# A change to a kernel

A Trainium2 kernel in raw Bass. Each change is traced through the code before it is run; then its result is given, and at the end why.

## The inputs

From the reference program:

~~~python
D_MODEL = 1024
BATCH = 1
SEQ = 2048
DEPTH = 1
GRID_W = 64
CTX_LEN = 256
DN_HEADS = 4
DN_HEAD_DIM = 128
DN_WIDTH = DN_HEADS * DN_HEAD_DIM
DN_CHUNK = 64
DN_CONV_W = 3
HY_WIDTH = 256
HY_BANDS = 16
HY_EMB = 1 + 2 * HY_BANDS
HY_ORDER = 64
HY_CONV_W = 3
HY_TARGET = 1e-2
HY_FAST = 0.3
HY_SLOW = 1.5
SC_WIDTH = 256
SC_CONV_W = 3
N_BRANCH = 3
A_COLS = 4 * DN_WIDTH + 4 * DN_HEADS
B_OFF = A_COLS
C_OFF = B_OFF + 3 * HY_WIDTH
G_OFF = C_OFF + 3 * SC_WIDTH
N_IN = G_OFF + N_BRANCH * D_MODEL
N_EXPERTS = 16
CAPACITY_FACTOR = 2
EXPERT_FF = 768
NORM_EPS = 1e-6
kernel_name = "hybrid_deltanet_hyena_shortconv_ecmoe_diffusion"
~~~

The reference program's inputs, by name, type and shape:

~~~text
x: float32 [1, 2048, 1024]
c: float32 [1, 1024]
ctx: float32 [1, 256, 1024]
c_ctx: float32 [1024]
ada_w: float32 [1, 1024, 6144]
ada_b: float32 [1, 6144]
norm1_g: float32 [1, 1024]
norm2_g: float32 [1, 1024]
w_in: float32 [1, 1024, 6672]
dn_conv_w: float32 [1, 3, 1536]
dn_a_log: float32 [1, 2, 4]
dn_dt_bias: float32 [1, 2, 4]
dn_norm_g: float32 [1, 128]
hy_conv_w: float32 [1, 3, 768]
hy_conv_b: float32 [1, 768]
hy_w1: float32 [1, 33, 64]
hy_b1: float32 [1, 64]
hy_w2: float32 [1, 64, 64]
hy_b2: float32 [1, 64]
hy_w3: float32 [1, 64, 512]
hy_freq: float32 [1, 64]
hy_d_bias: float32 [1, 256]
sc_conv_w: float32 [1, 3, 256]
w_branch_a: float32 [1, 512, 1024]
w_branch_b: float32 [1, 256, 1024]
w_branch_c: float32 [1, 256, 1024]
w_out: float32 [1, 1024, 1024]
router_w: float32 [1, 1024, 16]
exp_w_gate: float32 [1, 16, 1024, 768]
exp_w_up: float32 [1, 16, 1024, 768]
exp_w_down: float32 [1, 16, 768, 1024]
final_norm_g: float32 [1024]
~~~

## The kernel

This version passes the check below. Parts that the changes do not touch are left out, as marked.

~~~python
import math
from contextlib import ExitStack
import numpy as np
import concourse.bass as bass
from concourse import mybir
F32 = mybir.dt.float32
U32 = mybir.dt.uint32
ALU = mybir.AluOpType
ACT = mybir.ActivationFunctionType
AXX = mybir.AxisListType.X
ds = bass.ds
P = 128
D = 1024
KD = D // P
SEQ, CTX = 2048, 256
TOK = CTX + SEQ
TW = 512
NT = SEQ // TW
# ... lines 19 to 22 left out
HW = 256
# ... lines 24 to 28 left out
FN = 64
FK = FN // 2 + 1
FR = SEQ // FN
NE, CAP, FF = 16, 256, 768
FT = FF // P
# ... lines 34 to 37 left out
R_HYW, R_HYB, R_SCW, R_HYD, R_DNW, R_MLP = 41, 59, 65, 71, 73, 109
N_ROWS = 112
def shape_tables():
# ... lines 41 to 57 left out
    k2 = np.arange(FN)
# ... lines 59 to 82 left out
    win = np.exp(-t[:, None] * deltas)
# ... lines 84 to 88 left out
def build(nc, A, out, stop=99):
    scr = lambda name, shape: nc.dram_tensor(name, shape, F32).ap()
    sz_d = scr("sz_d", (16, P, HEADS, P))
    kT_d, qT_d, kN_d, vN_d = [scr(n, (NCH, P, HEADS, P)) for n in ("kT_d", "qT_d", "kN_d", "vN_d")]
    o_d = [scr(n, (NCH, P, HEADS, P)) for n in ("of_d", "ob_d")]
    z_d, y_d = scr("z_d", (SEQ, HW)), scr("y_d", (SEQ, HW))
    h_d = scr("h_d", (SEQ, 2 * HW))
# ... lines 96 to 102 stand in the diff
            used.append(nc.alloc_semaphore(name))
            return used[-1]
        def recycle():
# ... lines 106 to 108 left out
        def sbt(stack, name, shape, dt=F32):
            return stack.enter_context(nc.sbuf_tensor(name, shape, dt))
        PS = [top.enter_context(nc.psum_tensor(f"bank{i}", [P, 512], F32)) for i in range(8)]
        settled = top.enter_context(nc.semaphore("settled"))
        def plainly(eng):
            eng.sem_inc(settled, 1)
# ... lines 115 to 117 left out
        cols = sbt(top, "cols", [P, N_ROWS])
        modb = sbt(top, "modb", [P, 4, D])
        sh1 = sbt(top, "sh1", [P, KD, 2])
        gain1 = sbt(top, "gain1", [P, KD, 2])
        with ExitStack() as st:
            rows = sbt(st, "rows", [P, P])
            small = sbt(st, "small", [P, 16])
            csil = sbt(st, "csil", [P, 2, KD])
# ... lines 126 to 137 stand in the diff
                    sp.dma_start(eye[:, :], A["t_eye"]).then_inc(rows_in, 16)
                    sp.wait_ge(rows_zero, 2)
                    k8 = lambda v: v.rearrange("(k p) -> k p", p=P)
                    parts = [(R_C, k8(A["c"][0, :])), (R_CC, k8(A["c_ctx"])), (R_ADAB, k8(A["ada_b"][0, 0:2 * D])),
# ... lines 142 to 149 left out
                    for r, name in enumerate(("hy_freq", "hy_b1", "hy_b2")):
                        sp.dma_start(rows[R_MLP + r:R_MLP + r + 1, 0:64], A[name]).then_inc(rows_in, 16)
                    sp.dma_start(modb[:, :, :].rearrange("p a b -> p (a b)"),
                                 A["ada_b"][:, 2 * D:6 * D].to_broadcast([P, 4 * D])).then_inc(bcast_in, 16)
                    sp.dma_start(n2g[:, :], A["norm2_g"].to_broadcast([P, D])).then_inc(bcast_in, 16)
                    with sp.Fori(0, 6) as i:
                        for b in range(2):
# ... lines 157 to 177 stand in the diff
                    def link(ins):
                        n[0] += 1
                        ins.then_inc(v_chain, 1)
# ... lines 181 to 183 left out
                    dve.tensor_copy(cols[:, :], PS[0][:, 0:N_ROWS]).then_inc(cols_ok, 1)
                    dve.tensor_scalar_max(small[:, :], PS[0][:, 0:16], CLAMP).then_inc(cols_ok, 1)
                    dve.wait_ge(sil_e, 1)
                    link(dve.tensor_scalar_add(small[:, :], small[:, :], 1.0))
                    link(dve.reciprocal(small[:, :], small[:, :]))
                    link(dve.tensor_tensor(csil[:, :, :].rearrange("p a b -> p (a b)"), small[:, :], cols[:, 0:16], ALU.mult))
# ... lines 190 to 200 stand in the diff
                    bias = cols[:, R_ADAB:R_ADAB + 16].unsqueeze(2).to_broadcast([P, 16, 2])
                    n1 = cols[:, R_N1:R_N1 + KD].unsqueeze(2).to_broadcast([P, KD, 2])
                    link(dve.tensor_tensor(sh1[:, :, :], m1[:, 0:8, :], bias[:, 0:8, :], ALU.add))
                    link(dve.tensor_tensor(gain1[:, :, :], m1[:, 8:16, :], bias[:, 8:16, :], ALU.add))
                    link(dve.scalar_tensor_tensor(gain1[:, :, :], gain1[:, :, :], 1.0, n1, ALU.add, ALU.mult))
                @block.tensor
                def _(pe):
# ... lines 208 to 210 left out
                    with pe.Fori(0, 2) as i:
                        for b in range(2):
                            pe.wait_ge(ada_in[b], i * 16 + 16)
                            for m in range(4):
                                for k in range(KD):
                                    last = pe.matmul(PS[1][:, ds(i * 16 + b * 8 + m * 2, 2)],
                                                     ada[:, b, k, m * P:(m + 1) * P], csil[:, :, k],
                                                     start=(k == 0), stop=(k == KD - 1))
                                    if m == 3 and k == KD - 1:
# ... lines 220 to 236 stand in the diff
        PH = top.enter_context(ExitStack())
        hT = sbt(PH, "hT", [P, KD, TOK])
        with ExitStack() as st:
            xb = sbt(st, "xb", [P, 2, 4, D])
# ... lines 241 to 245 left out
            with nc.Block() as block:
                @block.sync
                def _(sp):
                    sp.dma_start(xb[:, 1, 0:2, :], A["ctx"][0].rearrange("(j p) c -> p j c", p=P)).then_inc(x_in[1], 16)
                    with sp.Fori(0, 2) as i:
                        for b in range(2):
                            sp.wait_ge(x_free, i * 2 + b + 1)
                            sp.dma_start(xb[:, b, :, :], A["x"][0, ds(i * 1024 + b * 512, 512), :]
                                         .rearrange("(j p) c -> p j c", p=P)).then_inc(x_in[b], 16)
                @block.scalar
                def _(act):
                    def group(b, tiles, g, loads):
                        act.wait_ge(x_in[b], loads)
                        act.wait_ge(xn_ok, g + 1)
                        for j in range(tiles):
                            act.activation(sq[:, j, :], xb[:, b, j, :], ACT.Square,
                                           accum_out=ss[:, b, j:j + 1]).then_inc(ss_ok, 1)
# ... lines 263 to 342 left out
                def _(sp):
                    with sp.Fori(0, HEADS) as h:
                        for kind in range(4):
                            sp.wait_ge(w_free, h * 4 + kind + 1)
                            sp.dma_start(wq[:, kind, :, :], A["w_in"][0, :, ds(h * P + kind * DNW, P)]
                                         .rearrange("(k p) c -> p k c", p=P)).then_inc(w_in_ok[kind], 16)
# ... lines 349 to 534 left out
                def _(sp):
                    sp.dma_start(wg[:, :, :], A["w_in"][0, :, 4 * DNW:A_COLS].rearrange("(k p) c -> p k c", p=P)).then_inc(gw_in, 16)
                    sp.dma_start(dtb[:, :], A["dn_dt_bias"].rearrange("a d h -> a (d h)").to_broadcast([P, 8])).then_inc(gw_in, 16)
                    sp.dma_start(alog[:, :], A["dn_a_log"].rearrange("a d h -> a (d h)").to_broadcast([P, 8])).then_inc(gw_in, 16)
                    sp.dma_start(tri[:, :, :], A["t_tri"]).then_inc(gw_in, 16)
# ... lines 540 to 610 left out
        with ExitStack() as st:
# ... lines 612 to 618 left out
            at_ok, n_ok, nb_ok, off_ok, tt0_ok = sem("at_ok"), sem("n_ok"), sem("nb_ok"), sem("off_ok"), sem("tt0_ok")
# ... lines 620 to 629 left out
            def at(it, l, q):
                return it * 4 * NL + (4 * l + q + 1)
# ... lines 632 to 638 left out
            with nc.Block() as block:
                @block.sync
                def _(sp):
                    def load(it, q, ahead):
                        c = chunk(it, q, ahead)
                        for buf, src in ((kT, kT_d), (qT, qT_d), (kN, kN_d), (vN, vN_d)):
                            sp.dma_start(buf[:, q, :, :], src[ds(c, 1), :, :, :].rearrange("a p h t -> p (a h) t")).then_inc(ld[q], 16)
# ... lines 646 to 766 left out
                def _(dve):
# ... lines 768 to 772 left out
                    with dve.Fori(0, STEPS // 2) as it:
# ... lines 774 to 791 left out
                        for s in range(2):
# ... lines 793 to 803 left out
                            for q in qs:
# ... lines 805 to 807 left out
                                dve.tensor_tensor(S[:, d], S[:, d], b4(4 * d + 3), ALU.add).then_inc(s_ok, 1)
                                dve.wait_ge(o1_ok, it * 4 + q + 1)
                                dve.tensor_tensor(O[:, q], O[:, q], b4(4 * d), ALU.add).then_inc(o_ok, 1)
                                dve.sem_inc(item_free[q], 1)
        if stop == 5:
# ... lines 813 to 888 stand in the diff
        yaT = sbt(yst, "yaT", [P, HEADS, SEQ])
        zT = yaT[:, 0:2, :]
        with ExitStack() as st:
# ... lines 892 to 900 left out
            with nc.Block() as block:
                @block.sync
                def _(sp):
                    with sp.Fori(0, 2) as h:
                        for kind in range(6):
                            sp.wait_ge(w_free, h * 6 + kind + 1)
                            sp.dma_start(wh[:, kind, :, :], A["w_in"][0, :, ds(h * P + (B_OFF + kind * HW), P)]
                                         .rearrange("(k p) c -> p k c", p=P)).then_inc(w_ok[kind], 16)
# ... lines 909 to 931 left out
                def _(act):
# ... lines 933 to 935 left out
                    with act.Fori(0, 2) as h:
                        for u, (kind, n) in enumerate(kinds):
# ... lines 938 to 948 left out
                            if kind < 3:
# ... lines 950 to 953 left out
                                dst = (x0T[:, ds(h, 1), sl].rearrange("p a t -> p (a t)"), x1s[:, sl], tmp[:, n % 2, :])[kind]
# ... lines 955 to 971 left out
                def _(pool):
                    pool.sem_inc(zc_ok, 2)
                    with pool.Fori(0, 2) as h:
                        for n in range(NT):
                            pool.wait_ge(z_ok, h * NT + n + 1)
                            plainly(pool)
                            pool.tensor_copy(zT[:, ds(h, 1), n * TW:(n + 1) * TW].rearrange("p a t -> p (a t)"),
                                             tmp[:, n % 2, :]).then_inc(zc_ok, 1)
                @block.vector
                def _(dve):
# ... lines 982 to 984 left out
                    with dve.Fori(0, 2) as h:
                        for u, (kind, n) in enumerate(kinds):
# ... lines 987 to 1003 left out
                            else:
                                dst = (x0T[:, ds(h, 1), sl].rearrange("p a t -> p (a t)"), x1s[:, sl], tmp[:, n % 2, :])[kind]
# ... lines 1006 to 1023 left out
        NB = 4
# ... lines 1025 to 1034 left out
                def _(sp):
                    with sp.Fori(0, NBLK // 2) as i:
                        for b in range(2):
                            blk = ds(i * 2 * NB + b * NB, NB)
                            sp.wait_ge(b_free, i * 2 + b + 1)
                            sp.dma_start(zb[:, b], z_d.rearrange("(a n) c -> a n c", n=FN)[:, blk, :]).then_inc(b_in[b], 16)
                            sp.dma_start(hb[:, b], h_d.rearrange("(a n) c -> a n c", n=FN)[:, blk, :]).then_inc(b_in[b], 16)
                            sp.dma_start(fw[:, b], A["t_fa"][:, blk, :]).then_inc(b_in[b], 16)
# ... lines 1043 to 1103 left out
                def _(sp):
                    sp.dma_start(gm[:, :, :], A["t_g"]).then_inc(g_in, 16)
                    def body(n, b, k):
                        sp.wait_ge(s_free, n + 1)
                        for s in range(3):
                            for r in range(2):
                                sp.dma_start(sp_in[r * FN:(r + 1) * FN, b, s], fa_d[s, r, ds(k, 3), :, :].rearrange("k n c -> n k c")).then_inc(s_in[b], 16)
                    blocks(sp, body)
# ... lines 1112 to 1174 left out
                def _(pool):
                    def body(n, b, k):
                        for v in range(2):
                            pool.wait_ge(sp_pr, n * 4 + v * 2 + 5)
                            pool.tensor_tensor(yp[:, v, 0, :], yp[:, v, 0, :], yp[:, v, 1, :], ALU.add).then_inc(sp_y, 1)
                    blocks(pool, body)
# ... lines 1181 to 1224 left out
                def _(act):
                    with act.Fori(0, NBLK // 2) as i:
                        for b in range(2):
                            act.wait_ge(d_ev, i * NB + b * (NB // 2) + NB // 2 + 4)
                            act.dma_start(y_d.rearrange("(a n) c -> a n c", n=FN)[:, ds(i * 2 * NB + b * NB, NB), :], ys[:, b]).then_inc(d_st[b], 16)
                    for b in range(2):
                        act.wait_ge(d_st[b], 16 * (NBLK // 2 + 1))
# ... lines 1232 to 1234 left out
        TILES = SEQ // P
# ... lines 1236 to 1324 left out
        with ExitStack() as st:
# ... lines 1326 to 1333 left out
            with nc.Block() as block:
                @block.sync
                def _(sp):
                    for b in range(2):
                        sp.sem_inc(mg_st[b], 16)
                    def load(m, b):
                        for j in range(3):
                            sp.dma_start(gw[:, b, j], A["w_in"][0, :, ds(m * P + (G_OFF + j * D), P)].rearrange("(k p) c -> p k c", p=P)).then_inc(m_in[b], 16)
                        for name, at, k in (("w_branch_a", 0, 4), ("w_branch_b", 4, 2), ("w_branch_c", 6, 2)):
                            sp.dma_start(bw[:, b, at:at + k], A[name][0, :, ds(m * P, P)].rearrange("(k p) c -> p k c", p=P)).then_inc(m_in[b], 16)
# ... lines 1344 to 1414 left out
        fgb = sbt(fst, "fgb", [P, D])
        with ExitStack() as st:
# ... lines 1417 to 1426 left out
            with nc.Block() as block:
# ... lines 1428 to 1527 left out
                def _(pool):
                    with pool.Fori(0, TILES // 4) as i:
                        for j in range(4):
# ... lines 1531 to 1534 left out
                            pool.tensor_tensor(x1[:, b, :], x1[:, b, :], xt[:, b, :], ALU.add).then_inc(x1_ok, 1)
                            pool.wait_ge(hm_ok, at + 1)
                            pool.tensor_tensor(h2[:, b, :], h2[:, b, :], modb[:, 1, :], ALU.add).then_inc(h2_ok, 1)
        if stop == 13:
            return
        idxP, valP = sbt(fst, "idxP", [P, 2, NE], U32), sbt(fst, "valP", [P, 2, NE])
# ... lines 1541 to 1551 stand in the diff
                            dve.wait_ge(k_rp, at + 1)
                            dve.wait_ge(k_cp, at * 2 + 2)
                            plainly(dve)
                            dve.max(m8[:, b, :], affT[:, :]).then_inc(k_mx, 1)
                            dve.wait_ge(k_mx, at + 1)
                            plainly(dve)
                            dve.max_index(i8[:, b, :], m8[:, b, :], affT[:, :]).then_inc(k_ix, 1)
                            dve.wait_ge(k_ix, at + 1)
                            plainly(dve)
# ... lines 1561 to 1567 stand in the diff
                    with act.Fori(0, CAP // 16) as i:
                        for b in range(2):
                            at = i * 2 + b
                            act.wait_ge(k_ix, at + 1)
# ... lines 1572 to 1577 stand in the diff
                    for j in range(2):
# ... lines 1579 to 1629 stand in the diff
                            pe.wait_ge(xe_in[b], i * 32 + 32)
                            for k2 in range(KD // 2):
                                pe.wait_ge(xe_cp, at * 4 + k2 + 1)
# ... lines 1633 to 1635 left out
                                last.then_inc(xe_tr, 1)
                            pe.wait_ge(xe_cp, at * 4 + 8)
                            pe.wait_ge(wgu_in[b], i * 32 + 32)
# ... lines 1639 to 1646 left out
                            pe.sem_inc(wgu_free, 1)
                            pe.wait_ge(wd_in, at * 16 + 16)
                            pe.wait_ge(hid_ok, at * FT + FT + 2)
                            for m in range(4):
                                j, c = m // 2, m % 2
                                pe.wait_ge(ye_ok, at * 4 + m - 1) if m >= 2 else None
                                for f in range(FT):
                                    last = pe.matmul(PS[6 + c][:, :], hid[:, f, j * P:(j + 1) * P], wd[:, f, c * 512:(c + 1) * 512],
                                                     start=(f == 0), stop=(f == FT - 1))
# ... lines 1656 to 1745 stand in the diff
        "exp_w_down", "final_norm_g"]
def kernel(**inputs):
# ... lines 1748 to 1752 left out
    A = {n: nc.dram_tensor(f"in_{n}", a.shape, F32, kind="ExternalInput").ap() for n, a in given.items()}
# ... lines 1754 to 1757 left out
~~~

## The check

Each version is built for the chip and then run in the instruction-level simulator with its race detector on. The run must end, and the outputs must be finite and agree with the reference within bounds. A version can fail by a data race, a semaphore race, a deadlock, NaN or inf, wrong values, a read of memory that it has not written, or a refusal by the build. The simulator fills memory that was never written with NaN and refuses most reads of bytes that still belong to an earlier tile. The race detector takes semaphore waits and drains, with what follows from them, as order. Queue order serves between TensorE's matmuls and transposes, except in the row-tile case below; on another engine it does not order a compute instruction's write after an earlier compute instruction's read, whatever the distance. It also counts as data races, when nothing orders them, two engines on one PSUM bank and 32-partition quadrant, reads included; two matmuls from different row tiles of one tiling mode into one bank and quadrant; and two Pool instructions in which different Q7 cores both read or both write the same 16 partitions, the cores being counted from each operand's start partition. A wait on an engine's compute instruction covers its earlier compute instructions. Most reads of SBUF or PSUM bytes last written under another tensor's name are refused, padding included.

## Change 1, to the kernel above

~~~diff
--- before.py
+++ after.py
@@ -96,7 +96,7 @@
     fa_d = scr("fa_d", (3, 2, FK, FN, HW))
     fb_d = scr("fb_d", (2, FN, FK, HW))
     mg_d = scr("mg_d", (KD, P, SEQ))
-    x1_d, h2_d, acc_d = scr("x1_d", (SEQ, D)), scr("h2_d", (SEQ, D)), scr("acc_d", (SEQ, D))
+    x1_d, h2_d = scr("x1_d", (SEQ, D)), scr("h2_d", (SEQ, D))
     with ExitStack() as top:
         used = []
         def sem(name):
@@ -126,12 +126,21 @@
             csilb = sbt(st, "csilb", [P, KD, P])
             ada = sbt(st, "ada", [P, 2, KD, 512])
             n2g = sbt(st, "n2g", [P, D])
-            zero = sbt(st, "zero", [P, 4096])
             rows_zero, rows_in, rows_T = sem("rows_zero"), sem("rows_in"), sem("rows_T")
             bcast_in, ada_in, ada_free = sem("bcast_in"), [sem("ada_in0"), sem("ada_in1")], sem("ada_free")
             a_chain, v_chain = sem("a_chain_m"), sem("v_chain_m")
             cols_ok, sil_e, sil_ok = sem("cols_ok"), sem("sil_e"), sem("sil_ok")
-            mod_mm, mod_ev, zero_st = sem("mod_mm"), sem("mod_ev"), sem("zero_st")
+            mod_mm, mod_ev = sem("mod_mm"), sem("mod_ev")
+            feat, hw, win = sbt(st, "feat", [33, 2, TW]), sbt(st, "hw", [P, 2, 4, TW]), sbt(st, "win", [P, 2, 4, TW])
+            w1, w2, w3 = sbt(st, "w1", [33, 64]), sbt(st, "w2", [64, 64]), sbt(st, "w3", [64, 2 * HW])
+            arg, turns, hid = sbt(st, "arg", [64, TW]), sbt(st, "turns", [64, TW]), sbt(st, "hid", [64, 2, TW])
+            mw_in, f_in, f_st, hw_free = sem("mw_in"), [sem("f_in0"), sem("f_in1")], [sem("f_st0"), sem("f_st1")], sem("hw_free")
+            l_mm, l_arg, l_sin, l3_mm, l3_ok, f_ch = sem("l_mm"), sem("l_arg"), sem("l_sin"), sem("l3_mm"), sem("l3_ok"), sem("f_ch")
+            L3 = [PS[6], PS[7], PS[0], PS[4]]
+            MAGIC = 1.5 * 2 ** 23
+            PI2_HI = 6.28125
+            PI2_LO = 2 * math.pi - PI2_HI
+            STEPS_SIN = 6
             with nc.Block() as block:
                 @block.sync
                 def _(sp):
@@ -157,21 +166,36 @@
                             sp.wait_ge(ada_free, i * 2 + b + 1)
                             sp.dma_start(ada[:, b, :, :], A["ada_w"][0, :, ds(i * 1024 + b * 512, 512)]
                                          .rearrange("(k p) c -> p k c", p=P)).then_inc(ada_in[b], 16)
-                    sp.wait_ge(rows_zero, 3)
-                    for j in range(4):
-                        sp.dma_start(acc_d[j * 512:(j + 1) * 512, :].rearrange("(p a) c -> p (a c)", p=P),
-                                     zero[:, :]).then_inc(zero_st, 16)
-                    sp.wait_ge(zero_st, 64)
                 @block.gpsimd
                 def _(pool):
                     pool.memset(rows[:, :], 0.0).then_inc(rows_zero, 1)
                     pool.memset(ones[:, :], 1.0).then_inc(rows_zero, 1)
-                    pool.memset(zero[:, :], 0.0).then_inc(rows_zero, 1)
                     pool.memset(epst[:, :], EPS)
+                    for buf, name in ((w1, "hy_w1"), (w2, "hy_w2"), (w3, "hy_w3")):
+                        pool.dma_start(buf[:, :], A[name][0]).then_inc(mw_in, 16)
+                    def load(u, v):
+                        pool.dma_start(feat[:, v, :], A["t_feat"][:, ds(u * TW, TW)]).then_inc(f_in[v], 16)
+                        pool.dma_start(win[:, v], A["t_win"][ds(u * TW, TW), :].rearrange("(j p) c -> p j c", p=P)).then_inc(f_in[v], 16)
+                    for v in range(2):
+                        load(v, v)
+                    with pool.Fori(0, NT // 2) as i:
+                        for v in range(2):
+                            pool.wait_ge(l3_ok, i * 8 + v * 4 + 4)
+                            pool.dma_start(h_d[ds(i * (2 * TW) + v * TW, TW), :].rearrange("(j p) c -> p j c", p=P), hw[:, v]).then_inc(f_st[v], 16)
+                            load((i * 2 + v + 2) % NT, v)
+                            pool.wait_ge(f_st[v], i * 16 + 16)
+                            pool.sem_inc(hw_free, 1)
+                    for v in range(2):
+                        pool.wait_ge(f_in[v], 32 * (NT // 2 + 1))
                 @block.scalar
                 def _(act):
                     act.wait_ge(cols_ok, 2)
                     act.activation(small[:, :], small[:, :], ACT.Exp, scale=-1.0).then_inc(sil_e, 1)
+                    with act.Fori(0, NT // 2) as i:
+                        for v in range(2):
+                            for l in range(2):
+                                act.wait_ge(l_arg, i * 4 + v * 2 + l + 1)
+                                act.activation(hid[:, l, :], arg[:, :], ACT.Sin).then_inc(l_sin, 1)
                 @block.vector
                 def _(dve):
                     n = [0]
@@ -190,11 +214,36 @@
                     dve.tensor_copy(csilb[:, :, :], csil[:, 0, :].unsqueeze(2).to_broadcast([P, KD, P])).then_inc(sil_ok, 1)
                     dve.wait_ge(bcast_in, 32)
                     mb = modb[:, :, :].rearrange("p a b -> p (a b)")
-                    with dve.Fori(0, 4) as i:
-                        for b in range(2):
-                            dve.wait_ge(mod_mm, i * 2 + b + 5)
-                            dst = mb[:, ds(i * 1024 + b * 512, 512)]
-                            dve.tensor_tensor(dst, PS[2 + b][:, :], dst, ALU.add).then_inc(mod_ev, 1)
+                    def layer(i, v, l):
+                        at = lambda n: i * 4 * STEPS_SIN + (v * 2 + l) * STEPS_SIN + n
+                        dve.wait_ge(l_mm, i * 4 + v * 2 + l + 1)
+                        dve.tensor_scalar(arg[:, :], PS[4 + l][0:64, :], cols[0:64, R_MLP + 1 + l:R_MLP + 2 + l],
+                                          cols[0:64, R_MLP:R_MLP + 1], ALU.add, ALU.mult).then_inc(f_ch, 1)
+                        dve.wait_ge(f_ch, at(1))
+                        dve.tensor_scalar(turns[:, :], arg[:, :], 1 / (2 * math.pi), MAGIC, ALU.mult, ALU.add).then_inc(f_ch, 1)
+                        dve.wait_ge(f_ch, at(2))
+                        dve.tensor_scalar(turns[:, :], turns[:, :], -MAGIC, None, ALU.add).then_inc(f_ch, 1)
+                        dve.wait_ge(f_ch, at(3))
+                        dve.scalar_tensor_tensor(arg[:, :], turns[:, :], -PI2_HI, arg[:, :], ALU.mult, ALU.add).then_inc(f_ch, 1)
+                        dve.wait_ge(f_ch, at(4))
+                        dve.scalar_tensor_tensor(arg[:, :], turns[:, :], -PI2_LO, arg[:, :], ALU.mult, ALU.add).then_inc(f_ch, 1)
+                        dve.wait_ge(f_ch, at(5))
+                        dve.tensor_scalar(arg[:, :], arg[:, :], 3.1415925, -3.1415925, ALU.min, ALU.max).then_inc(f_ch, 1)
+                        dve.wait_ge(f_ch, at(6))
+                        dve.sem_inc(l_arg, 1)
+                    dve.sem_inc(hw_free, 2)
+                    with dve.Fori(0, 2) as i:
+                        for c in range(4):
+                            v, l = c // 2, c % 2
+                            layer(i, v, l)
+                            dve.wait_ge(mod_mm, i * 4 + c + 5)
+                            dst = mb[:, ds(i * 2048 + c * 512, 512)]
+                            dve.tensor_tensor(dst, PS[2 + c % 2][:, :], dst, ALU.add).then_inc(mod_ev, 1)
+                            if l == 1:
+                                dve.wait_ge(hw_free, i * 2 + v + 1)
+                                for j in range(4):
+                                    dve.wait_ge(l3_mm, i * 8 + v * 4 + j + 1)
+                                    dve.tensor_tensor(hw[:, v, j, :], L3[j][:, :], win[:, v, j, :], ALU.mult).then_inc(l3_ok, 1)
                     dve.wait_ge(mod_ev, 8)
                     link(dve.scalar_tensor_tensor(modb[:, 2, :], modb[:, 2, :], 1.0, n2g[:, :], ALU.add, ALU.mult))
                     m1 = PS[1][:, 0:32].rearrange("p (m s) -> p m s", s=2)
@@ -220,17 +269,32 @@
                                         last.then_inc(mod_mm, 1)
                             pe.wait_ge(mod_mm, i * 2 + b + 1)
                             pe.sem_inc(ada_free, 1)
-                    with pe.Fori(0, 4) as i:
-                        for b in range(2):
-                            pe.wait_ge(ada_in[b], i * 16 + 48)
+                    pe.wait_ge(mw_in, 48)
+                    with pe.Fori(0, 2) as i:
+                        for c in range(4):
+                            b, v, l = c % 2, c // 2, c % 2
+                            if l == 0:
+                                pe.wait_ge(f_in[v], i * 32 + 32)
+                                pe.wait_ge(l3_ok, i * 8 + v * 4) if v else None
+                                plainly(pe)
+                                pe.matmul(PS[4][0:64, :], w1[:, :], feat[:, v, :], start=True, stop=True).then_inc(l_mm, 1)
+                            else:
+                                pe.wait_ge(l_sin, i * 4 + v * 2 + 1)
+                                plainly(pe)
+                                pe.matmul(PS[5][0:64, :], w2[:, :], hid[:, 0, :], start=True, stop=True).then_inc(l_mm, 1)
+                            pe.wait_ge(ada_in[b], i * 32 + (c // 2) * 16 + 48)
                             if b == 0:
-                                pe.wait_ge(mod_mm, i * 2 + 4)
+                                pe.wait_ge(mod_mm, i * 4 + c + 4)
                             for k in range(KD):
                                 last = pe.matmul(PS[2 + b][:, :], csilb[:, k, :], ada[:, b, k, :],
                                                  start=(k == 0), stop=(k == KD - 1))
                             last.then_inc(mod_mm, 1)
-                            pe.wait_ge(mod_mm, i * 2 + b + 5)
-                            pe.wait_ge(mod_ev, i * 2 + b + 1)
+                            if l == 1:
+                                pe.wait_ge(l_sin, i * 4 + v * 2 + 2)
+                                for j in range(4):
+                                    pe.matmul(L3[j][:, :], hid[:, 1, j * P:(j + 1) * P], w3[:, :], start=True, stop=True).then_inc(l3_mm, 1)
+                            pe.wait_ge(mod_mm, i * 4 + c + 5)
+                            pe.wait_ge(mod_ev, i * 4 + c + 1)
                             pe.sem_inc(ada_free, 1)
         if stop == 1:
             return
@@ -813,76 +877,6 @@
             return
         gst.close()
         recycle()
-        with ExitStack() as st:
-            feat, hw, win = sbt(st, "feat", [33, TW]), sbt(st, "hw", [P, 4, TW]), sbt(st, "win", [P, 4, TW])
-            w1, w2, w3 = sbt(st, "w1", [33, 64]), sbt(st, "w2", [64, 64]), sbt(st, "w3", [64, 2 * HW])
-            arg, turns, hid = sbt(st, "arg", [64, TW]), sbt(st, "turns", [64, TW]), sbt(st, "hid", [64, 2, TW])
-            mw_in, f_in, f_free, f_st = sem("mw_in"), sem("f_in"), sem("f_free"), sem("f_st")
-            l_mm, l_arg, l_sin, l3_mm, l3_ok, f_ch = sem("l_mm"), sem("l_arg"), sem("l_sin"), sem("l3_mm"), sem("l3_ok"), sem("f_ch")
-            MAGIC = 1.5 * 2 ** 23
-            PI2_HI = 6.28125
-            PI2_LO = 2 * math.pi - PI2_HI
-            STEPS_SIN = 6
-            with nc.Block() as block:
-                @block.sync
-                def _(sp):
-                    for buf, name in ((w1, "hy_w1"), (w2, "hy_w2"), (w3, "hy_w3")):
-                        sp.dma_start(buf[:, :], A[name][0]).then_inc(mw_in, 16)
-                    with sp.Fori(0, NT) as i:
-                        sp.wait_ge(f_free, i + 1)
-                        sp.dma_start(feat[:, :], A["t_feat"][:, ds(i * TW, TW)]).then_inc(f_in, 16)
-                        sp.dma_start(win[:, :, :], A["t_win"][ds(i * TW, TW), :].rearrange("(j p) c -> p j c", p=P)).then_inc(f_in, 16)
-                        sp.wait_ge(l3_ok, i * 4 + 4)
-                        sp.dma_start(h_d[ds(i * TW, TW), :].rearrange("(j p) c -> p j c", p=P), hw[:, :, :]).then_inc(f_st, 16)
-                        sp.wait_ge(f_st, i * 16 + 16)
-                        plainly(sp)
-                @block.tensor
-                def _(pe):
-                    pe.wait_ge(mw_in, 48)
-                    with pe.Fori(0, NT) as i:
-                        pe.wait_ge(f_in, i * 32 + 32)
-                        plainly(pe)
-                        pe.matmul(PS[0][0:64, :], w1[:, :], feat[:, :], start=True, stop=True).then_inc(l_mm, 1)
-                        pe.wait_ge(l_sin, i * 2 + 1)
-                        plainly(pe)
-                        pe.matmul(PS[1][0:64, :], w2[:, :], hid[:, 0, :], start=True, stop=True).then_inc(l_mm, 1)
-                        pe.wait_ge(l_sin, i * 2 + 2)
-                        for j in range(4):
-                            pe.matmul(PS[2 + j][:, :], hid[:, 1, j * P:(j + 1) * P], w3[:, :], start=True, stop=True).then_inc(l3_mm, 1)
-                @block.scalar
-                def _(act):
-                    with act.Fori(0, NT) as i:
-                        for l in range(2):
-                            act.wait_ge(l_arg, i * 2 + l + 1)
-                            act.activation(hid[:, l, :], arg[:, :], ACT.Sin).then_inc(l_sin, 1)
-                @block.vector
-                def _(dve):
-                    dve.sem_inc(f_free, 1)
-                    with dve.Fori(0, NT) as i:
-                        for l in range(2):
-                            at = lambda n: i * 2 * STEPS_SIN + l * STEPS_SIN + n
-                            dve.wait_ge(l_mm, i * 2 + l + 1)
-                            dve.tensor_scalar(arg[:, :], PS[l][0:64, :], cols[0:64, R_MLP + 1 + l:R_MLP + 2 + l],
-                                              cols[0:64, R_MLP:R_MLP + 1], ALU.add, ALU.mult).then_inc(f_ch, 1)
-                            dve.wait_ge(f_ch, at(1))
-                            dve.tensor_scalar(turns[:, :], arg[:, :], 1 / (2 * math.pi), MAGIC, ALU.mult, ALU.add).then_inc(f_ch, 1)
-                            dve.wait_ge(f_ch, at(2))
-                            dve.tensor_scalar(turns[:, :], turns[:, :], -MAGIC, None, ALU.add).then_inc(f_ch, 1)
-                            dve.wait_ge(f_ch, at(3))
-                            dve.scalar_tensor_tensor(arg[:, :], turns[:, :], -PI2_HI, arg[:, :], ALU.mult, ALU.add).then_inc(f_ch, 1)
-                            dve.wait_ge(f_ch, at(4))
-                            dve.scalar_tensor_tensor(arg[:, :], turns[:, :], -PI2_LO, arg[:, :], ALU.mult, ALU.add).then_inc(f_ch, 1)
-                            dve.wait_ge(f_ch, at(5))
-                            dve.tensor_scalar(arg[:, :], arg[:, :], 3.1415925, -3.1415925, ALU.min, ALU.max).then_inc(f_ch, 1)
-                            dve.wait_ge(f_ch, at(6))
-                            dve.sem_inc(l_arg, 1)
-                        for j in range(4):
-                            dve.wait_ge(l3_mm, i * 4 + j + 1)
-                            dve.tensor_tensor(hw[:, j, :], PS[2 + j][:, :], win[:, j, :], ALU.mult).then_inc(l3_ok, 1)
-                        dve.wait_ge(l3_ok, i * 4 + 4)
-                        dve.sem_inc(f_free, 1)
-        if stop == 6:
-            return
         yst = top.enter_context(ExitStack())
         x0T = sbt(yst, "x0T", [P, 2, SEQ])
         ycT = sbt(yst, "ycT", [P, 2, SEQ])
@@ -1541,11 +1535,35 @@
         with ExitStack() as st:
             m8, i8 = sbt(st, "m8", [NE, 2, 8]), sbt(st, "i8", [NE, 2, 8], U32)
             vals, idxf = sbt(st, "vals", [NE, CAP]), sbt(st, "idxf", [NE, CAP])
-            k_mx, k_ix, k_rp, k_cp, k_tr = sem("k_mx"), sem("k_ix"), sem("k_rp"), sem("k_cp"), sem("k_tr")
+            k_mx, k_ix, k_rp, k_cp, k_tr, slots_ok = sem("k_mx"), sem("k_ix"), sem("k_rp"), sem("k_cp"), sem("k_tr"), sem("slots_ok")
+            wgu = sbt(st, "wgu", [P, 2, 2, KD, FF])
+            wd = sbt(st, "wd", [P, FT, D])
+            xe, xeT = sbt(st, "xe", [P, 2, 2, D]), sbt(st, "xeT", [P, KD, CAP])
+            hid, sgm, gm1 = sbt(st, "hid_e", [P, FT, CAP]), sbt(st, "sgm", [P, 2, CAP]), sbt(st, "gm1", [P, 2, CAP])
+            ye = sbt(st, "ye", [P, 2, D])
+            idc = sbt(st, "idc", [P, 2, 2], U32)
+            wgu_in, wgu_free, wd_in, wd_free = [sem("wgu_in0"), sem("wgu_in1")], sem("wgu_free"), sem("wd_in"), sem("wd_free")
+            id_ok, xe_in, xe_tr, xe_cp, gu_mm, sg_ok, gs_ok, hid_ok = sem("id_ok"), [sem("xe_in0"), sem("xe_in1")], sem("xe_tr"), sem("xe_cp"), sem("gu_mm"), sem("sg_e"), sem("gs_ok"), sem("hid_ok")
+            dn_mm, ye_ok, ye_st, ye_free = sem("dn_mm"), sem("ye_ok"), sem("ye_st"), sem("ye_free")
             with nc.Block() as block:
+                @block.sync
+                def _(sp):
+                    with sp.Fori(0, NE // 2) as i:
+                        for b in range(2):
+                            e = ds(i * 2 + b, 1)
+                            sp.wait_ge(wgu_free, i * 2 + b + 1)
+                            for g, name in enumerate(("exp_w_gate", "exp_w_up")):
+                                sp.dma_start(wgu[:, b, g], A[name][0, e, :, :].rearrange("a (k p) f -> p (a k) f", p=P)).then_inc(wgu_in[b], 16)
+                            sp.wait_ge(wd_free, i * 2 + b + 1)
+                            sp.dma_start(wd[:, :, :], A["exp_w_down"][0, e, :, :].rearrange("a (k p) f -> p (a k) f", p=P)).then_inc(wd_in, 16)
                 @block.vector
                 def _(dve):
                     dve.sem_inc(k_rp, 1)
+                    dve.sem_inc(wgu_free, 2)
+                    dve.sem_inc(wd_free, 1)
+                    dve.sem_inc(ye_free, 1)
+                    dve.sem_inc(hid_ok, 2)
+                    dve.sem_inc(gs_ok, 2)
                     with dve.Fori(0, CAP // 16) as i:
                         for b in range(2):
                             at = i * 2 + b
@@ -1561,7 +1579,22 @@
                             dve.match_replace(affT[:, :], m8[:, b, :], affT[:, :], -1.0).then_inc(k_rp, 1)
                     dve.wait_ge(k_tr, 1)
                     dve.tensor_copy(idxP[:, :, :].rearrange("p j e -> p (j e)"), PS[0][:, 0:32])
-                    dve.tensor_copy(valP[:, :, :].rearrange("p j e -> p (j e)"), PS[0][:, 32:64])
+                    dve.tensor_copy(valP[:, :, :].rearrange("p j e -> p (j e)"), PS[0][:, 32:64]).then_inc(slots_ok, 1)
+                    with dve.Fori(0, NE // 2) as i:
+                        for b in range(2):
+                            at = i * 2 + b
+                            for f in range(FT):
+                                dve.wait_ge(sg_ok, at * FT + f + 1)
+                                dve.tensor_tensor(gm1[:, f % 2, :], sgm[:, f % 2, :], PS[4 + f % 2][:, 0:CAP], ALU.mult).then_inc(gs_ok, 1)
+                                dve.wait_ge(gs_ok, at * FT + f + 3)
+                                dve.tensor_tensor(hid[:, f, :], gm1[:, f % 2, :], PS[4 + f % 2][:, CAP:2 * CAP], ALU.mult).then_inc(hid_ok, 1)
+                            dve.wait_ge(ye_free, at + 1)
+                            for m in range(4):
+                                j, c = m // 2, m % 2
+                                dve.wait_ge(dn_mm, at * 4 + m + 1)
+                                g2 = modb[:, 3, c * 512:(c + 1) * 512]
+                                dve.scalar_tensor_tensor(ye[:, j, c * 512:(c + 1) * 512], PS[6 + c][:, :], valP[:, j, ds(at, 1)], g2,
+                                                         ALU.mult, ALU.mult).then_inc(ye_ok, 1)
                 @block.scalar
                 def _(act):
                     act.sem_inc(k_cp, 4)
@@ -1572,6 +1605,17 @@
                             plainly(act)
                             act.activation(vals[:, ds(i * 16 + b * 8, 8)], m8[:, b, :], ACT.Copy).then_inc(k_cp, 1)
                             act.activation(idxf[:, ds(i * 16 + b * 8, 8)], i8[:, b, :], ACT.Copy).then_inc(k_cp, 1)
+                    act.sem_inc(xe_cp, 4)
+                    with act.Fori(0, NE // 2) as i:
+                        for b in range(2):
+                            at = i * 2 + b
+                            for k2 in range(KD // 2):
+                                act.wait_ge(xe_tr, at * 4 + k2 + 1)
+                                act.activation(xeT[:, 2 * k2:2 * k2 + 2, :].rearrange("p k t -> p (k t)"), PS[k2][:, :], ACT.Copy).then_inc(xe_cp, 1)
+                            for f in range(FT):
+                                act.wait_ge(gu_mm, at * FT + f + 1)
+                                act.wait_ge(gs_ok, at * FT + f + 1)
+                                act.activation(sgm[:, f % 2, :], PS[4 + f % 2][:, 0:CAP], ACT.Sigmoid).then_inc(sg_ok, 1)
                 @block.tensor
                 def _(pe):
                     pe.wait_ge(k_cp, 4 + 2 * (CAP // 8))
@@ -1579,51 +1623,6 @@
                         pe.transpose(PS[0][:, j * NE:(j + 1) * NE], idxf[:, j * P:(j + 1) * P], eye[0:NE, 0:NE])
                         last = pe.transpose(PS[0][:, 32 + j * NE:32 + (j + 1) * NE], vals[:, j * P:(j + 1) * P], eye[0:NE, 0:NE])
                     last.then_inc(k_tr, 1)
-        if stop == 14:
-            return
-        with ExitStack() as st:
-            wgu = sbt(st, "wgu", [P, 2, 2, KD, FF])
-            wd = sbt(st, "wd", [P, FT, D])
-            xe, xeT = sbt(st, "xe", [P, 2, 2, D]), sbt(st, "xeT", [P, KD, CAP])
-            hid, sgm, gm1 = sbt(st, "hid_e", [P, FT, CAP]), sbt(st, "sgm", [P, 2, CAP]), sbt(st, "gm1", [P, 2, CAP])
-            ye = sbt(st, "ye", [P, 2, D])
-            idc = sbt(st, "idc", [P, 2, 2], U32)
-            wgu_in, wgu_free, wd_in, wd_free = [sem("wgu_in0"), sem("wgu_in1")], sem("wgu_free"), sem("wd_in"), sem("wd_free")
-            id_ok, xe_in, xe_tr, xe_cp, gu_mm, sg_ok, gs_ok, hid_ok = sem("id_ok"), [sem("xe_in0"), sem("xe_in1")], sem("xe_tr"), sem("xe_cp"), sem("gu_mm"), sem("sg_e"), sem("gs_ok"), sem("hid_ok")
-            dn_mm, ye_ok, ye_st, ye_free = sem("dn_mm"), sem("ye_ok"), sem("ye_st"), sem("ye_free")
-            with nc.Block() as block:
-                @block.sync
-                def _(sp):
-                    with sp.Fori(0, NE // 2) as i:
-                        for b in range(2):
-                            e = ds(i * 2 + b, 1)
-                            sp.wait_ge(wgu_free, i * 2 + b + 1)
-                            for g, name in enumerate(("exp_w_gate", "exp_w_up")):
-                                sp.dma_start(wgu[:, b, g], A[name][0, e, :, :].rearrange("a (k p) f -> p (a k) f", p=P)).then_inc(wgu_in[b], 16)
-                            sp.wait_ge(wd_free, i * 2 + b + 1)
-                            sp.dma_start(wd[:, :, :], A["exp_w_down"][0, e, :, :].rearrange("a (k p) f -> p (a k) f", p=P)).then_inc(wd_in, 16)
-                @block.gpsimd
-                def _(pool):
-                    def gather(at, b, ready):
-                        pool.wait_ge(id_ok, ready)
-                        plainly(pool)
-                        for j in range(2):
-                            pool.indirect_dma_start(xe[:, b, j, :], None, h2_d, bass.IndirectOffsetOnAxis(idc[:, b, j:j + 1], 0)).then_inc(xe_in[b], 16)
-                    gather(0, 0, 1)
-                    with pool.Fori(0, NE // 2) as i:
-                        for b in range(2):
-                            at = i * 2 + b
-                            gather(at + 1, 1 - b, at + 2)
-                            for j in range(2):
-                                pool.wait_ge(ye_ok, at * 4 + j * 2 + 2)
-                                plainly(pool)
-                                pool.indirect_dma_start(acc_d, bass.IndirectOffsetOnAxis(idc[:, b, j:j + 1], 0), ye[:, j, :], None,
-                                                        compute_op=ALU.add).then_inc(ye_st, 16)
-                            pool.wait_ge(ye_st, at * 32 + 32)
-                            pool.sem_inc(ye_free, 1)
-                    pool.wait_ge(xe_in[0], 32 * (NE // 2 + 1))
-                @block.tensor
-                def _(pe):
                     with pe.Fori(0, NE // 2) as i:
                         for b in range(2):
                             at = i * 2 + b
@@ -1656,90 +1655,67 @@
                                 last.then_inc(dn_mm, 1)
                             pe.wait_ge(dn_mm, at * 4 + 4)
                             pe.sem_inc(wd_free, 1)
-                @block.scalar
-                def _(act):
-                    act.sem_inc(xe_cp, 4)
-                    with act.Fori(0, NE // 2) as i:
+                @block.gpsimd
+                def _(pool):
+                    def gather(e, b, ready):
+                        pool.tensor_copy(idc[:, b, :], idxP[:, :, e].rearrange("p j a -> p (j a)")).then_inc(id_ok, 1)
+                        pool.wait_ge(id_ok, ready)
+                        plainly(pool)
+                        for j in range(2):
+                            pool.indirect_dma_start(xe[:, b, j, :], None, h2_d, bass.IndirectOffsetOnAxis(idc[:, b, j:j + 1], 0)).then_inc(xe_in[b], 16)
+                    pool.wait_ge(slots_ok, 1)
+                    gather(ds(0, 1), 0, 1)
+                    with pool.Fori(0, NE // 2) as i:
                         for b in range(2):
                             at = i * 2 + b
-                            for k2 in range(KD // 2):
-                                act.wait_ge(xe_tr, at * 4 + k2 + 1)
-                                act.activation(xeT[:, 2 * k2:2 * k2 + 2, :].rearrange("p k t -> p (k t)"), PS[k2][:, :], ACT.Copy).then_inc(xe_cp, 1)
-                            for f in range(FT):
-                                act.wait_ge(gu_mm, at * FT + f + 1)
-                                act.wait_ge(gs_ok, at * FT + f + 1)
-                                act.activation(sgm[:, f % 2, :], PS[4 + f % 2][:, 0:CAP], ACT.Sigmoid).then_inc(sg_ok, 1)
-                @block.vector
-                def _(dve):
-                    dve.sem_inc(wgu_free, 2)
-                    dve.sem_inc(wd_free, 1)
-                    dve.sem_inc(ye_free, 1)
-                    dve.sem_inc(hid_ok, 2)
-                    dve.sem_inc(gs_ok, 2)
-                    dve.tensor_copy(idc[:, 0, :], idxP[:, :, 0]).then_inc(id_ok, 1)
-                    with dve.Fori(0, NE // 2) as i:
-                        for b in range(2):
-                            at = i * 2 + b
-                            dve.wait_ge(ye_free, at + 1)
-                            e = ds((at + 1) % NE, 1)
-                            dve.tensor_copy(idc[:, 1 - b, :], idxP[:, :, e].rearrange("p j a -> p (j a)")).then_inc(id_ok, 1)
-                            for f in range(FT):
-                                dve.wait_ge(sg_ok, at * FT + f + 1)
-                                dve.tensor_tensor(gm1[:, f % 2, :], sgm[:, f % 2, :], PS[4 + f % 2][:, 0:CAP], ALU.mult).then_inc(gs_ok, 1)
-                                dve.wait_ge(gs_ok, at * FT + f + 3)
-                                dve.tensor_tensor(hid[:, f, :], gm1[:, f % 2, :], PS[4 + f % 2][:, CAP:2 * CAP], ALU.mult).then_inc(hid_ok, 1)
-                            for m in range(4):
-                                j, c = m // 2, m % 2
-                                dve.wait_ge(dn_mm, at * 4 + m + 1)
-                                dve.tensor_scalar(ye[:, j, c * 512:(c + 1) * 512], PS[6 + c][:, :], valP[:, j, ds(at, 1)], None, ALU.mult).then_inc(ye_ok, 1)
+                            gather(ds((at + 1) % NE, 1), 1 - b, at + 2)
+                            for j in range(2):
+                                pool.wait_ge(ye_ok, at * 4 + j * 2 + 2)
+                                plainly(pool)
+                                pool.indirect_dma_start(x1_d, bass.IndirectOffsetOnAxis(idc[:, b, j:j + 1], 0), ye[:, j, :], None,
+                                                        compute_op=ALU.add).then_inc(ye_st, 16)
+                            pool.wait_ge(ye_st, at * 32 + 32)
+                            pool.sem_inc(ye_free, 1)
+                    pool.wait_ge(xe_in[0], 32 * (NE // 2 + 1))
         if stop == 15:
             return
         with ExitStack() as st:
-            ac, x1b, sqf = sbt(st, "ac", [P, 2, D]), sbt(st, "x1b", [P, 2, D]), sbt(st, "sqf", [P, 2, D])
-            sf = sbt(st, "sf", [P, 2, 1])
-            n_in, n_m, n_a, n_sq, n_ln, n_rt, n_ok, n_st = [sem("n_in0"), sem("n_in1")], sem("n_m"), sem("n_a"), sem("n_sq"), sem("n_ln"), sem("n_rt"), sem("nf_ok"), [sem("n_st0"), sem("n_st1")]
+            NB = 4
+            x1b, sqf = sbt(st, "x1b", [P, NB, D]), sbt(st, "sqf", [P, 2, D])
+            sf = sbt(st, "sf", [P, NB, 1])
+            n_in, n_sq, n_ln, n_rt, n_ok = [sem(f"n_in{b}") for b in range(NB)], sem("n_sq"), sem("n_ln"), sem("n_rt"), sem("nf_ok")
+            n_st = [sem(f"n_st{b}") for b in range(NB)]
             with nc.Block() as block:
                 @block.sync
                 def _(sp):
-                    for b in range(2):
+                    for b in range(NB):
                         sp.sem_inc(n_st[b], 16)
-                    with sp.Fori(0, TILES // 2) as i:
-                        for b in range(2):
-                            rows_ = ds(i * 256 + b * P, P)
+                    with sp.Fori(0, TILES // NB) as i:
+                        for b in range(NB):
                             sp.wait_ge(n_st[b], i * 16 + 16)
-                            sp.dma_start(ac[:, b, :], acc_d[rows_, :]).then_inc(n_in[b], 16)
-                            sp.dma_start(x1b[:, b, :], x1_d[rows_, :]).then_inc(n_in[b], 16)
+                            sp.dma_start(x1b[:, b, :], x1_d[ds(i * (NB * P) + b * P, P), :]).then_inc(n_in[b], 16)
                 @block.vector
                 def _(dve):
-                    with dve.Fori(0, TILES // 2) as i:
-                        for b in range(2):
-                            at = i * 2 + b
-                            dve.wait_ge(n_in[b], i * 32 + 32)
-                            dve.tensor_tensor(ac[:, b, :], ac[:, b, :], modb[:, 3, :], ALU.mult).then_inc(n_m, 1)
-                            dve.wait_ge(n_rt, at + 1)
-                            dve.scalar_tensor_tensor(ac[:, b, :], x1b[:, b, :], sf[:, b, :], fgb[:, :], ALU.mult, ALU.mult).then_inc(n_ok, 1)
-                @block.gpsimd
-                def _(pool):
-                    with pool.Fori(0, TILES // 2) as i:
-                        for b in range(2):
-                            pool.wait_ge(n_m, i * 2 + b + 1)
-                            pool.tensor_tensor(x1b[:, b, :], x1b[:, b, :], ac[:, b, :], ALU.add).then_inc(n_a, 1)
+                    with dve.Fori(0, TILES // NB) as i:
+                        for b in range(NB):
+                            dve.wait_ge(n_rt, i * NB + b + 1)
+                            dve.scalar_tensor_tensor(x1b[:, b, :], x1b[:, b, :], sf[:, b, :], fgb[:, :], ALU.mult, ALU.mult).then_inc(n_ok, 1)
                 @block.scalar
                 def _(act):
                     act.preload_act_table_set("natural_log_exp_and_others")
-                    with act.Fori(0, TILES // 2) as i:
-                        for b in range(2):
-                            at = i * 2 + b
-                            act.wait_ge(n_a, at + 1)
-                            act.activation(sqf[:, b, :], x1b[:, b, :], ACT.Square, accum_out=sf[:, b, :]).then_inc(n_sq, 1)
+                    with act.Fori(0, TILES // NB) as i:
+                        for b in range(NB):
+                            at = i * NB + b
+                            act.wait_ge(n_in[b], i * 16 + 16)
+                            act.activation(sqf[:, b % 2, :], x1b[:, b, :], ACT.Square, accum_out=sf[:, b, :]).then_inc(n_sq, 1)
                             act.wait_ge(n_sq, at + 1)
                             act.activation(sf[:, b, :], sf[:, b, :], ACT.Ln, bias=epst[:, 0:1], scale=1.0 / D).then_inc(n_ln, 1)
                             act.wait_ge(n_ln, at + 1)
                             act.activation(sf[:, b, :], sf[:, b, :], ACT.Exp, scale=-0.5).then_inc(n_rt, 1)
                             act.wait_ge(n_ok, at + 1)
-                            act.dma_start(out[0, ds(i * 256 + b * P, P), :], ac[:, b, :]).then_inc(n_st[b], 16)
-                    for b in range(2):
-                        act.wait_ge(n_st[b], 16 * (TILES // 2 + 1))
+                            act.dma_start(out[0, ds(i * (NB * P) + b * P, P), :], x1b[:, b, :]).then_inc(n_st[b], 16)
+                    for b in range(NB):
+                        act.wait_ge(n_st[b], 16 * (TILES // NB + 1))
 _INS = ["x", "c", "ctx", "c_ctx", "ada_w", "ada_b", "norm1_g", "norm2_g", "w_in", "dn_conv_w", "dn_a_log", "dn_dt_bias",
         "dn_norm_g", "hy_conv_w", "hy_conv_b", "hy_w1", "hy_b1", "hy_w2", "hy_b2", "hy_w3", "hy_freq", "hy_d_bias",
         "sc_conv_w", "w_branch_a", "w_branch_b", "w_branch_c", "w_out", "router_w", "exp_w_gate", "exp_w_up",
~~~

### Trace

**Step 1. Hunks in order.**
- DRAM: `acc_d` goes.
- Block 1 allocations: `zero` and `zero_st` go. The Hyena filter MLP arrives: `feat`, `hw` and `win` with two slots each, `w1`–`w3`, `arg`, `turns`, `hid`, twelve semaphores, and `L3 = [PS[6], PS[7], PS[0], PS[4]]`.
- sync: the zero stores of `acc_d` go.
- gpsimd: loads weights and `feat`/`win`, stores `h_d`, increments `hw_free`.
- scalar: Sin loop. vector: `layer`, then the modb add, then the L3 products. tensor: layer matmuls in PS[4]/PS[5], mod matmuls in PS[2]/PS[3], and L3.
- The old filter block goes.
- Top-k and expert blocks merge. The `idc` copy moves to Pool behind `slots_ok`, `ye` is multiplied by modb row 3, and the scatter adds into `x1_d`.
- Final norm: four slots, `x1b` in place, no `ac`.

**Step 2. Space in block 1.** Per partition the additions are feat 4096, hw 16384, win 16384, w1 and w2 256 each, w3 2048, arg 2048, turns 2048 and hid 4096, which is 47616 bytes. `zero` returns 16384. The block's visible rest is mainly ada 32768, modb 16384, csilb 4096 and n2g 4096, far below about 208 KiB. Space is no issue here.

**Step 3. Loads and stores on Pool.** Do `f_in` counts match? The preload gives `f_in[0]` = `f_in[1]` = 32. At i=0, v=0, after `l3_ok` ≥ 4, the load of u=2 takes `f_in[0]` to 64. PE waits `i * 32 + 32`: 32, then 64. The trailing loads wrap through `% NT` and the end waits for 96. Overwriting `feat[:, v]` and `win[:, v]` follows `l3_ok` of that slot, so their readers have finished. `hw[:, v]` at i=1, v=0 needs `hw_free` ≥ 3: two initial and one after `f_st[0]` ≥ 16. At v=1 it needs 4. Counts agree, and every store of `h_d` is waited for.

**Step 4. Can the interleaving deadlock?** At i=0, c=0, PE issues layer 0 (`l_mm` 1) and the mod group (`mod_mm` 5), then waits `mod_ev` ≥ 1. DVE runs the layer, waits `mod_mm` 5, adds, and `mod_ev` becomes 1. At c=1, PE waits `l_sin` 1, issues layer 1 (`l_mm` 2) and mod (6), waits `l_sin` 2, and issues four L3 matmuls. DVE finishes the layer, adds, then takes `l3_mm` 1 to 4. At c=2, PE waits `l3_ok` ≥ 4, which DVE reaches without further PE work. `ada_in` thresholds are 48, 48, 64, 64 at i=0 and 80, 80, 96, 96 at i=1, matching six loads per slot. No cycle appears.

**Step 5. PSUM banks PS[0], PS[6], PS[7].** PS[0] holds the transposed rows read into `cols` and `small`. The first L3 write follows `l_sin` 2, which follows DVE's `l_arg` 2, after those reads. For later trips, L3 at i=1, c=1 follows `l_sin` 6, hence a DVE layer issued and completed after the old L3 products; a wait on an engine's compute instruction covers its earlier compute instructions. These banks hold.

**Step 6. PSUM bank PS[4], used twice.** It receives layer 0 in `PS[4][0:64, :]` and the fourth L3 product. What keeps a new layer 0 from landing before DVE has read the old L3[3]? The line is `pe.wait_ge(l3_ok, i * 8 + v * 4) if v else None`.
- i=0, v=0: nothing earlier is there.
- i=0, v=1: wait `l3_ok` ≥ 4, which covers the v=0 products.
- i=1, v=0: Python drops the wait. The previous contents are L3[3] from i=0, v=1, whose read makes `l3_ok` 8.

Other waits on PE before that matmul must be tried. At the end of i=0, c=3, PE waits `mod_mm` ≥ 8 and `mod_ev` ≥ 4. DVE issues the `mod_ev` add before the L3 products of that c:
`dve.tensor_tensor(dst, PS[2 + c % 2][:, :], dst, ALU.add).then_inc(mod_ev, 1)` precedes `if l == 1:`. So `mod_ev` 4 says nothing about the four products after it. Next is `pe.wait_ge(f_in[v], i * 32 + 32)`, `f_in[0]` ≥ 64. That load was issued by Pool at i=0, v=0, after `l3_ok` ≥ 4 only, not 8. `plainly(pe)` shows one increment of `settled`; PE's increment cannot show DVE's progress (lines 115 to 117 are left out).

**Step 7. Does timing or another chain rescue it?** While PE has issued the L3 matmuls, `mod_ev` 4 arrives early, since the DVE add comes straight after layer 1. DVE then works through PS[6], PS[7], PS[0], PS[4], each 512 columns from PSUM, several hundred nanoseconds apiece at the VectorE 1× rate. PE meanwhile issues `pe.matmul(PS[4][0:64, :], w1[:, :], feat[:, v, :], ...)`. That matmul writes partitions 0 to 63 of the bank whose 128 partitions DVE is to read in `L3[j][:, :]` at j=3. Nothing orders the two. The Trainium skill's PSUM page states that two engines on one bank and quadrant at once raise a collision and that the hardware does not stall. The write may also precede the read and give wrong `hw` values, but the unordered pair comes first.

**Step 8. The hid buffer.** `hid[:, 1]` is rewritten by ScalarE after `l_arg`, which follows an `l_mm` issued after the old L3 matmuls; TensorE completes in order. That side is ordered.

**Step 9. Merged expert block.** PE's xeT transposes reuse PS[0] after `xe_in[0]` ≥ 32, which follows the gather, `slots_ok` and so both DVE reads of PS[0]. `idc[:, 1 - b]` is rewritten after `ye_st` of the previous expert, whose gather and scatter are complete. Counts: `id_ok` is 1, then `at + 2`. DVE now waits `ye_free` later, but `hid` reads of the previous expert are covered by its own wait on `dn_mm` `at * 4 + 4`. The `ye` operand set has one PSUM tensor, with modb and valP in SBUF, which is legal. The rows of one expert are distinct, and different experts are separated by `ye_st`.

**Step 10. Space and arithmetic there.** The merge adds m8, i8, vals and idxf: 64 + 64 + 1024 + 1024 = 2176 bytes beside about 166 KB; the full total cannot be formed. Gating each contribution by row 3 before summing into `x1_d` equals gating the sum.

**Step 11. Final norm.** `x1b[:, b]` is refilled after `n_st[b]` ≥ `i * 16 + 16`, the output store of that slot. DVE's read follows `n_rt`, after `n_in`. `sqf[:, b % 2]` is rewritten after the `n_sq` wait. These are ordered.

**Step 12. Forecast.** The fault is the missing `l3_ok` wait at i=1, v=0: a TensorE write and a VectorE read of PS[4], unordered in every schedule and likely overlapping in time. It arises in the first block, ahead of anything else. A data race on a PSUM bank is expected.

Verdict before the run: it fails with a data race (chance of passing: 5 in 100).

### Result

The version failed with a data race.

~~~text
PsumBankConflict: PSUM bank conflict (core 0): DVE READ(bank4) and the earlier PE WRITE(bank4) both use PSUM bank 4, partitions 0-31, and nothing orders them: the earlier instruction is PE instruction #174 and engine DVE is only synchronized with PE instructions through #173.
Prior Instruction I-584 :  PE Matmult out=[dt.float32@bank4_set:[[512, 64], [1, 512]]] in=[dt.float32@feat_set:[[1024, 33], [1, 512]], dt.float32@w1_set:[[64, 33], [1, 64]]] start_tensor_calc=True stop_tensor_calc=True tile_size=(64, 64) tile_position=(0, 0)  update:S[l_mm]++1
Current Instruction I-422 : DVE TensorTensor wait:S[l3_mm]>=R[DVE_tmp_419] out=[dt.float32@hw_set+3584:[[4096, 128], [1, 512]]] in=[dt.float32@bank4_set:[[512, 128], [1, 512]], dt.float32@win_set+3584:[[4096, 128], [1, 512]]] op=AluOpType.mult  update:S[l3_ok]++1
~~~

## Trying a fix

Steps 6 and 7 found this fault. PE Matmult I-584 (#174) writes layer 0 into bank 4; DVE TensorTensor I-422 reads L3[3] there, synchronized only through #173. The repair must supply the dropped wait on `l3_ok` at `v == 0`, count `i * 8`.

~~~diff
--- before.py
+++ after.py
@@ -276,5 +276,5 @@
                             if l == 0:
                                 pe.wait_ge(f_in[v], i * 32 + 32)
-                                pe.wait_ge(l3_ok, i * 8 + v * 4) if v else None
+                                pe.wait_ge(l3_ok, i * 8 + v * 4)
                                 plainly(pe)
                                 pe.matmul(PS[4][0:64, :], w1[:, :], feat[:, v, :], start=True, stop=True).then_inc(l_mm, 1)
~~~

At i=1, v=0 PE now waits for `l3_ok` 8, so DVE has read all four L3 banks. Those eight products need only `l3_mm` 8, issued before the wait, and `hw_free` 2, given at the start, so no cycle forms. At i=0 the threshold is 0 and passes; later increments follow that wait. The remaining risk is a second fault in the merged expert block or the final norm, including left-out lines and the unknown space total there. Chance of passing: 82 in 100.

The patched version passed the check.

The run confirms that this wait cures the fault; the patched version was not run on a chip. It gives up the overlap of layer 0 at i=1, v=0 with the preceding products. In the forecast, "need only `l3_mm` 8" is false: DVE also waits for `l_mm` 4 and `mod_mm` 8, both issued before the wait. The repair need not be this wait, as the try says it must. Another one, not run, places the fourth product in `PS[5]`: each later layer 1 waits for an `l_sin` that follows a DVE layer issued after the old products.

## Why change 1 failed

The rule is that two engines on one bank and quadrant need an order between them, reads included; it comes from the check and the Trainium skill's PSUM page, by which the hardware does not stall. Before the change, layer 0 wrote `PS[0]` and the L3 products read `PS[2 + j]`, so no bank was shared. A chip can be harmed too, by a collision or by overwritten `L3[3]` values (not run).

The trace in hindsight. Step 6 decided it: the v=0 wait is dropped, and `mod_ev` 4 and `f_in[0]` 64 prove only the earlier add and `l3_ok` 4. Recounted and holding: 47616 bytes in step 2, `ada_in` up to 96 in step 4, `l_sin` 6 in step 5, 2176 bytes in step 10. The result settles the doubt about a hidden order through `plainly(pe)`: the message shows none. The closings in steps 8, 9 and 11 are consistent with the pass of the patched version, which leaves those lines unchanged.

To carry over. When a change lets one PSUM bank serve two stages of a loop, find for every trip, the wrap to the next outer trip included, the wait that covers the last read of the bank, and check that the increment it relies on is made on completion of that read or is ordered after it.
